# A change to a kernel

A Trainium2 kernel in Tile. Each change is traced through the code before it is run; then its result is given, and at the end why.

## The inputs

From the reference program:

~~~python
D_MODEL = 1024
BATCH = 1
SEQ = 512
DEPTH = 2
MIX_WIDTH = D_MODEL
CONV_A_WIDTH = MIX_WIDTH // 4
DIFF_WIDTH = MIX_WIDTH // 2
CONF_WIDTH = MIX_WIDTH - CONV_A_WIDTH - DIFF_WIDTH
N_DIFF_HEADS = 4
DIFF_HEAD_DIM = DIFF_WIDTH // (2 * N_DIFF_HEADS)
DIFF_V_DIM = 2 * DIFF_HEAD_DIM
SHORT_CONV_K = 3
CONF_CONV_K = 31
ROPE_THETA = 10000.0
Q_BLOCK = 128
FFN_HIDDEN = -(-8 * D_MODEL // (3 * 256)) * 256
RMS_EPS = 1e-6
LN_EPS = 1e-5
IN_SPLITS = [CONV_A_WIDTH, CONV_A_WIDTH, CONV_A_WIDTH,
             DIFF_WIDTH, DIFF_WIDTH, DIFF_WIDTH,
             2 * CONF_WIDTH]
IN_WIDTH = sum(IN_SPLITS)
kernel_name = "hybrid_shortconv_diffattn_conformer"
_drawn_inputs = setup_inputs
def setup_inputs(seed: int = 0) -> dict:
    key = jax.random.key(seed)
    ks = iter(jax.random.split(key, 32))
    f32 = jnp.float32
    def nrm(shape, scale):
        return jax.random.normal(next(ks), shape, f32) * scale
    x = jax.random.normal(next(ks), (BATCH, SEQ, D_MODEL), f32)
    offsets = jax.random.randint(next(ks), (BATCH, 1), 0, 1024, dtype=jnp.int32)
    positions = offsets + jnp.arange(SEQ, dtype=jnp.int32)[None, :]
    return {
        "x": x,
        "positions": positions,
        "mix_norm_g": 1.0 + nrm((DEPTH, D_MODEL), 0.02),
        "w_in": nrm((DEPTH, D_MODEL, IN_WIDTH), D_MODEL ** -0.5),
        "short_conv_w": nrm((DEPTH, SHORT_CONV_K, CONV_A_WIDTH), SHORT_CONV_K ** -0.5),
        "glu_b": nrm((DEPTH, 2 * CONF_WIDTH), 0.02),
        "conf_dw_w": nrm((DEPTH, CONF_CONV_K, CONF_WIDTH), CONF_CONV_K ** -0.5),
        "conf_dw_b": nrm((DEPTH, CONF_WIDTH), 0.02),
        "conf_ln_g": 1.0 + nrm((DEPTH, CONF_WIDTH), 0.02),
        "conf_ln_b": nrm((DEPTH, CONF_WIDTH), 0.02),
        "lam_q1": nrm((DEPTH, DIFF_HEAD_DIM), 0.1),
        "lam_k1": nrm((DEPTH, DIFF_HEAD_DIM), 0.1),
        "lam_q2": nrm((DEPTH, DIFF_HEAD_DIM), 0.1),
        "lam_k2": nrm((DEPTH, DIFF_HEAD_DIM), 0.1),
        "diff_subln_g": 1.0 + nrm((DEPTH, DIFF_V_DIM), 0.02),
        "w_out": nrm((DEPTH, MIX_WIDTH, D_MODEL), MIX_WIDTH ** -0.5),
        "ffn_norm_g": 1.0 + nrm((DEPTH, D_MODEL), 0.02),
        "w_gate": nrm((DEPTH, D_MODEL, FFN_HIDDEN), D_MODEL ** -0.5),
        "w_up": nrm((DEPTH, D_MODEL, FFN_HIDDEN), D_MODEL ** -0.5),
        "w_down": nrm((DEPTH, FFN_HIDDEN, D_MODEL), FFN_HIDDEN ** -0.5),
        "final_norm_g": 1.0 + nrm((D_MODEL,), 0.02),
    }
def setup_inputs(seed=0):
    import zlib
    import numpy as np
    out = dict(_drawn_inputs(seed))
    spreads = {}
    factors = {'glu_b': 5.753,
     'conf_dw_b': 3.065,
     'conf_ln_g': 6.194,
     'conf_ln_b': 6.331,
     'lam_k1': 2.804,
     'diff_subln_g': 4.198,
     'ffn_norm_g': 3.298,
     'final_norm_g': 2.954}
    for name, (base, spread) in spreads.items():
        noise = np.random.default_rng([zlib.crc32(name.encode()), seed]).standard_normal(out[name].shape)
        drawn = base * np.exp(spread * noise) if base else spread * noise
        out[name] = __import__('jax').numpy.asarray(drawn.astype(out[name].dtype))
    for name, factor in factors.items():
        out[name] = (out[name] * factor).astype(out[name].dtype)
    return out
~~~

## The kernel

This version passes the check below.

~~~python
import functools
import math
from contextlib import ExitStack
import numpy as np
import concourse.bass as bass
import concourse.tile as tile
from concourse import mybir
from concourse._compat import with_exitstack
F32 = mybir.dt.float32
F32R = mybir.dt.float32r
I32 = mybir.dt.int32
AF = mybir.ActivationFunctionType
ALU = mybir.AluOpType
AX = mybir.AxisListType
PSUM = bass.MemoryType.PSUM
D = 1024
S = 512
L = 2
P = 128
KC = D // P
FF = 2816
FC = FF // P
FH = FC // 2
HD = 64
K3 = 3
K31 = 31
RMS_EPS = 1e-6
LN_EPS = 1e-5
QS = HD ** -0.5
NEG = -3.0e38
RQ = 0.375 * -0.5
UNITS = 96
KL = 4
FIN_POOL = [[0, 1, 2, 3, 4], [0, 1]]
C_MIXG, C_FFNG, C_SC, C_GLUB, C_DW, C_DWB, C_LNG, C_LNB, C_SUB = 0, 8, 16, 22, 26, 88, 90, 92, 94
C_LAYER = 95
C_FING = L * C_LAYER
C_INV = C_FING + 8
C_MISC = C_INV + 1
NCV = C_MISC + 1
YORDER = [0, 2, 3, 1, 4, 5, 6, 7]
YA, YB, YC = 3, 4, 6
OPEN = 7
DONE = [0, 1, 7, 2, 3, 4, 5, 6]
MAGIC = 12582912.0
TWO_PI = 6.283185307179586
def _parts():
    def cut(v, bits):
        e = math.floor(math.log2(abs(v)))
        q = 2.0 ** (e - bits + 1)
        return math.floor(v / q) * q
    p1 = cut(TWO_PI, 12)
    p2 = cut(TWO_PI - p1, 12)
    p3 = float(np.float32(TWO_PI - p1 - p2))
    return p1, p2, p3
@with_exitstack
def trunk(ctx, tc, xT, pos, wu, cv, lamv, cst, out):
    nc = tc.nc
    V, A, G, T = nc.vector, nc.scalar, nc.gpsimd, nc.tensor
    def pool(name, bufs, **kw):
        return ctx.enter_context(tc.tile_pool(name=name, bufs=bufs, **kw))
    cp = pool("cp", 1)
    pw = pool("pw", 7)
    ph = pool("ph", 8)
    py = pool("py", 4)
    pv = pool("pv", 3)
    pk = pool("pk", 2)
    pt = pool("pt", 6)
    pc = pool("pc", 4)
    pe = pool("pe", 4)
    sm = pool("sm", 4)
    acc = pool("acc", 2, space=PSUM)
    sc = pool("sc", 2, space=PSUM)
    tp = pool("tp", 1, space=PSUM)
    av = pool("av", 1, space=PSUM)
    cvt = cp.tile([P, NCV], F32, name="cvt")
    x = [cp.tile([P, S], F32, name=f"x{k}") for k in range(KC)]
    wraw = {}
    wtiles = {}
    nwt = [0]
    AHEAD = 7 - 1
    lead = [2]
    def load(u):
        if u in wraw or u >= L * UNITS:
            return
        wraw[u] = pw.tile([P, 2, 4 * P], F32, tag="raw", name=f"raw{u}", bufs=3)
        if u:
            eng = G if 4 < u % UNITS < 33 else nc.sync
            eng.dma_start(wraw[u].rearrange("p a b -> p (a b)"), wu[u])
        else:
            for j in range(2):
                nc.sync.dma_start(wraw[u][:, j, :], wu[u, :, 4 * P * j:4 * P * j + 4 * P])
    def prep(i, ahead=True):
        if i >= 2 * L * UNITS or i in wtiles:
            return
        u, half = divmod(i, 2)
        load(u)
        for k in range(1, 2 + half if ahead else 1):
            load(u + k)
        raw = wraw[u][:, half, :]
        t = pw.tile([P, 2, 4 * P], F32R, tag="w", name=f"w{i}")
        wtiles[i] = t
        A.copy(t[:, 0, :], raw)
        if 4 <= u % UNITS < 30 and i % 3:
            A.mul(t[:, 1, :], raw, -1.0)
            G.dma_start(t[:, 1, :], wu[u, :, 4 * P * half:4 * P * half + 4 * P], accum_op=ALU.add)
        else:
            sub = functools.partial(V.tensor_sub, t[:, 1, :], raw, t[:, 0, :].bitcast(F32))
            if ordered[0] and i > 5:
                subs.append(sub)
            else:
                sub()
    subs = []
    ordered = [False]
    def next_half():
        i = nwt[0]
        nwt[0] += 1
        while subs:
            subs.pop(0)()
        for j in range(lead[0] + 1):
            if held and j == lead[0]:
                held.append(i + j)
            else:
                prep(i + j, i + j > 5)
        return wtiles[i]
    held = []
    def release():
        for i in held[1:]:
            prep(i)
        del held[:]
    class Blocks:
        def __init__(self):
            self.n = 4
        def __call__(self):
            if self.n == 4:
                self.t, self.n = next_half(), 0
            c = slice(self.n * P, self.n * P + P)
            self.n += 1
            return self.t[:, 0, c], self.t[:, 1, c]
    block = Blocks()
    def mm3(ps, rh, first, last, w=None):
        hi, lo = w or block()
        T.matmul(ps, lhsT=hi, rhs=rh[:, 0, :], start=first, stop=False)
        T.matmul(ps, lhsT=hi, rhs=rh[:, 1, :], start=False, stop=False)
        T.matmul(ps, lhsT=lo, rhs=rh[:, 0, :], start=False, stop=last)
    def side_by_side(n):
        for k in range(KC - n):
            w = next_half()
            for j in range(4):
                yield k, j, w
        ws = [next_half() for _ in range(n)]
        for j in range(4):
            for k in range(n):
                yield KC - n + k, j, ws[k]
    def four(name):
        ps = [sc.tile([P, 2, S], F32, tag="sc", name=f"{name}{i}") for i in range(2)]
        return [ps[i // 2][:, i % 2, :] for i in range(4)]
    def unit(h, name, ps=None):
        if ps is None:
            ps = acc.tile([P, S], F32, tag="acc", name=name)
        for k in range(KC):
            mm3(ps, h[k], k == 0, k == KC - 1)
        return ps
    consts = {}
    def start():
        nc.sync.dma_start(cvt, cv)
        nc.sync.dma_start(x[0], xT[0])
        load(0)
        nc.sync.dma_start(x[1], xT[1])
        load(1)
        nc.sync.dma_start(x[2], xT[2])
        nc.sync.dma_start(x[3], xT[3])
        load(2)
        nc.sync.dma_start(x[4], xT[4])
        ones_d = cp.tile([P, P], F32, name="ones_d")
        pi = pt.tile([P, P], I32, tag="t", name="posi")
        G.dma_start(pi, pos)
        lv = pt.tile([P, L, 4, HD], F32, tag="t", name="lv")
        G.dma_start(lv, lamv.partition_broadcast(P))
        G.dma_start(ones_d, cst[:, 1, :])
        cs = pt.tile([P, 2, P], F32, tag="t", name="cs")
        G.dma_start(cs, cst[:, 0::2, :])
        warm = sm.tile([P, 1], F32, tag="nm", name="warm")
        V.memset(warm, 0.0)
        A.activation(warm, warm, AF.Sin)
        wz = pt.tile([P, S], mybir.dt.bfloat16, tag="t", name="wz")
        V.memset(wz, 0.0)
        wp = tp.tile([P, S], F32, tag="tp", name="wp")
        for _ in range(10):
            T.matmul(wp, lhsT=wz[:, :P], rhs=wz, start=True, stop=True)
        ones_r = cp.tile([P, P], F32R, name="ones_r")
        idr = cp.tile([P, P], F32R, name="idr")
        maskr = cp.tile([P, P], F32R, name="maskr")
        G.tensor_copy(ones_r, ones_d)
        G.tensor_copy(idr, cs[:, 0, :])
        G.tensor_copy(maskr, cs[:, 1, :])
        consts.update(ones_d=ones_d, ones_r=ones_r, idr=idr, maskr=maskr, ident=idr.bitcast(F32), pi=pi, lv=lv)
    def misc(i):
        return cvt[:, C_MISC + i:C_MISC + i + 1]
    half_pi = misc(0)
    def make_h(k, gcol):
        g = cvt[:, gcol + k:gcol + k + 1]
        h = ph.tile([P, 2, S], F32R, tag="h", name=f"h{k}")
        A.activation(h[:, 0, :], x[k], AF.Copy, scale=g)
        V.scalar_tensor_tensor(h[:, 1, :], x[k], g, h[:, 0, :].bitcast(F32), ALU.mult, ALU.subtract)
        return h
    def add_square(k, run, eng, last=None):
        if run is None:
            run = pt.tile([P, S], F32, tag="t", name="run")
            A.activation(run, x[k], AF.Square)
            return run
        sq = pt.tile([P, S], F32, tag="t", name="sq")
        A.activation(sq, x[k], AF.Square)
        (V if (k == KC - 1 if last is None else last) else eng).tensor_add(run, run, sq)
        return run
    def rsqrt(a, n, key):
        y = sm.tile([P, n], F32, tag=f"rq{key}", name=f"rq{key}", bufs=2)
        t = sm.tile([P, n], F32, tag=f"rt{key}", name=f"rt{key}", bufs=2)
        a2 = sm.tile([P, n], F32, tag=f"ra{key}", name=f"ra{key}", bufs=2)
        V.tensor_scalar(y.bitcast(I32), a.bitcast(I32), -0.5, 1597463007.0, ALU.mult, ALU.add)
        V.tensor_scalar(a2, a, 0.375 ** 2, None, ALU.mult)
        V.tensor_mul(t, a, y)
        V.tensor_mul(t, t, y)
        V.scalar_tensor_tensor(t, t, -10.0 / 3.0, t, ALU.add, ALU.mult)
        V.scalar_tensor_tensor(y, t, 5.0, y, ALU.add, ALU.mult)
        V.tensor_mul(t, a2, y)
        V.tensor_mul(t, t, y)
        V.scalar_tensor_tensor(y, t, -3.0, y, ALU.add, ALU.mult)
        return y
    def scale_of(parts, mul, eps, key, pool, ptag, n=4):
        ps = pool.tile([P, n], F32, tag=ptag, name="ssps")
        for b in range(n):
            for i, t in enumerate(parts):
                T.matmul(ps[:, b:b + 1], lhsT=t[:, b * P:b * P + P], rhs=consts["ones_d"][:, 0:1],
                         start=i == 0, stop=i == len(parts) - 1)
        a = sm.tile([P, n], F32, tag="sca" + key, name="sca", bufs=2)
        V.tensor_scalar(a, ps, mul, eps, ALU.mult, ALU.add)
        y = rsqrt(a, n, key)
        def diag(p, v, dt, tag, eng, **kw):
            dg = p.tile([P, n, P], dt, tag=tag, name="dg", **kw)
            for b in range(n):
                if eng is A:
                    A.activation(dg[:, b, :], consts["ident"], AF.Copy, scale=v[:, b:b + 1])
                else:
                    V.tensor_scalar(dg[:, b, :], consts["ident"], v[:, b:b + 1], None, ALU.mult)
            return dg.rearrange("p a b -> p (a b)")
        V.tensor_scalar(a, y, RQ * D, None, ALU.mult)
        if n < 4:
            dgs = [(diag(pe, a, F32, "at", V, bufs=2), consts["ones_d"])]
        else:
            ah = sm.tile([P, n], F32R, tag="ah" + key, name="ah", bufs=2)
            al = sm.tile([P, n], F32, tag="al" + key, name="al", bufs=2)
            V.tensor_copy(ah, a)
            V.tensor_sub(al, a, ah.bitcast(F32))
            dgs = [(diag(pt, ah.bitcast(F32), F32R, "t", V), consts["ones_r"]), (diag(pt, al, F32R, "t", A), consts["ones_r"])]
        yield y
        pb = pool.tile([P, n * P], F32, tag=ptag, name="rbc")
        for i, (dg, o) in enumerate(dgs):
            T.matmul(pb, lhsT=o, rhs=dg, start=i == 0, stop=i == len(dgs) - 1)
        yield pb
    def make_r(run):
        st = scale_of([run], 1.0, RMS_EPS, "r", tp, "tp")
        y = next(st)
        rT = sm.tile([P, 4], F32, tag="rT", name="rT", bufs=2)
        V.tensor_scalar(rT, y, RQ, None, ALU.mult)
        yield rT
        pb = next(st)
        r = cp.tile([P, S], F32, tag="r", name="r")
        A.copy(r, pb)
        yield r
    def rope_tables():
        p1, p2, p3 = _parts()
        w = pt.tile([P, 3, P], F32, tag="t", name="rt")
        ang, k, kl = (w[:, i, :] for i in range(3))
        kt = pt.tile([P, 3, P], F32R, tag="t", name="kh")
        kh = kt[:, 0, :]
        tab = kt[:, 1:3, :].bitcast(F32)
        cn, sn = tab[:, 0, :], tab[:, 1, :]
        V.tensor_copy(ang, consts["pi"])
        V.tensor_scalar(ang, ang, cvt[:, C_INV:C_INV + 1], None, ALU.mult)
        V.tensor_scalar(k, ang, 1.0 / TWO_PI, MAGIC, ALU.mult, ALU.add)
        V.tensor_scalar(k, k, -MAGIC, None, ALU.add)
        V.tensor_copy(kh, k)
        V.tensor_sub(kl, k, kh.bitcast(F32))
        yield
        for kk, p in ((kh.bitcast(F32), p1), (kl, p1), (kh.bitcast(F32), p2), (kl, p2), (k, p3)):
            V.scalar_tensor_tensor(ang, kk, -p, ang, ALU.mult, ALU.add)
        V.tensor_scalar(ang, ang, 3.1415925, -3.1415925, ALU.min, ALU.max)
        V.scalar_tensor_tensor(kl, ang, -1.0, ang, ALU.mult, ALU.min)
        yield
        A.activation(sn, ang, AF.Sin)
        A.activation(cn, kl, AF.Sin, bias=half_pi)
        dr = tc.dram_tile([32, 2, 4, P], F32, name="tab_dram")
        for b in range(4):
            (G, nc.sync)[b % 2].dma_start(dr[:, :, b, :], tab[32 * b:32 * b + 32, :, :])
        yield dr
    def steps_of(ps, h):
        for k in range(KC):
            mm3(ps, h[k], k == 0, k == KC - 1)
            if k == 2:
                later()
            yield
    pending = []
    def later():
        while pending:
            pending.pop(0)()
    def qk_units(g, kinds, h, cosr, sinr, packs, between):
        for isk in kinds:
            ps = []
            rest = turn_qk(isk, ps, cosr, sinr, packs)
            for i in range(2):
                ps.append(acc.tile([P, S], F32, tag="acc", name="qk"))
                yield from steps_of(ps[i], h)
                between(i)
                next(rest)
    def turn_qk(isk, ps, cosr, sinr, packs):
        t = [pt.tile([P, S], F32, tag="t", name=f"ro{i}") for i in range(4)]
        V.tensor_mul(t[0], ps[0], cosr)
        V.tensor_mul(t[1], ps[0], sinr)
        yield
        V.tensor_mul(t[2], ps[1], sinr)
        V.tensor_mul(t[3], ps[1], cosr)
        V.tensor_sub(t[0], t[0], t[2])
        V.tensor_add(t[1], t[1], t[3])
        if not packs:
            packs += [[pk.tile([P, n, S], F32R, tag=tag, name="p" + tag) for tag, n in (("q", 2), ("k", 4))]
                      for _ in range(2)]
        pending.append(functools.partial(split_and_pack, isk, t, packs))
        yield
    def split_and_pack(isk, t, packs):
        hls = [py.tile([P, 2, S], F32R, tag="yb", name="hl") for _ in range(2)]
        for ab in range(2):
            if isk:
                A.copy(hls[ab][:, 0, :], t[ab])
            else:
                A.mul(hls[ab][:, 0, :], t[ab], QS)
        for ab in range(2):
            o, hl = t[ab], hls[ab]
            if isk:
                V.tensor_sub(hl[:, 1, :], o, hl[:, 0, :].bitcast(F32))
            else:
                V.scalar_tensor_tensor(hl[:, 1, :], o, QS, hl[:, 0, :].bitcast(F32), ALU.mult, ALU.subtract)
        for hh in range(2):
            q, k = packs[hh]
            for ab in range(2):
                hl = hls[ab]
                for m in range(2):
                    src = slice(64 * hh + 32 * m, 64 * hh + 32 * m + 32)
                    for d in range(2):
                        dst = slice(64 * d + 32 * ab, 64 * d + 32 * ab + 32)
                        eng = nc.sync
                        if isk:
                            eng.dma_start(k[dst, 2 * m:2 * m + 2, :].bitcast(F32), hl[src].bitcast(F32))
                        else:
                            eng.dma_start(q[dst, m, :].bitcast(F32), hl[src, d, :].bitcast(F32))
    def values(h, rT, each):
        ws = four("v")
        for n, (k, b, w) in enumerate(side_by_side(1)):
            t = slice(b * P, b * P + P)
            T.matmul(ws[b], lhsT=h[k][:, 0, t], rhs=w[:, 0, :], start=k == 0, stop=False)
            T.matmul(ws[b], lhsT=h[k][:, 0, t], rhs=w[:, 1, :], start=False, stop=False)
            T.matmul(ws[b], lhsT=h[k][:, 1, t], rhs=w[:, 0, :], start=False, stop=k == KC - 1)
            if n == 3:
                later()
            if n % 4 == 3:
                each(n // 4)
        vt = []
        for b in range(4):
            if b % 2 == 0:
                t = pv.tile([P, 2, S], F32, tag="v", name=f"vt{b}")
            A.activation(t[:, b % 2, :], ws[b], AF.Copy, scale=rT[:, b:b + 1])
            vt.append(t[:, b % 2, :])
        return vt
    class Pair:
        def __init__(self, g, packs, vt, nlam, gsub):
            self.g, self.packs, self.vt, self.nlam, self.gsub = g, packs, vt, nlam, gsub
            self.lsum = sm.tile([P, 2, 8], F32, tag="lsum", name="lsum", bufs=2)
            self.ss = sm.tile([P, 8], F32, tag="ss", name="ss", bufs=2)
            self.e, self.at, self.raw = {}, {}, {}
            self.o = None
        def scores(self, b):
            hh, qb = divmod(b, 4)
            q, k = self.packs[hh]
            n = (qb + 1) * P
            qs = slice(qb * P, n)
            ps = sc.tile([P, 2, S], F32, tag="sc", name="ps")
            for m in range(2):
                T.matmul(ps[:, m, :n], lhsT=q[:, m, qs], rhs=k[:, 2 * m, :n], start=True, stop=False)
                T.matmul(ps[:, m, :n], lhsT=q[:, m, qs], rhs=k[:, 2 * m + 1, :n], start=False, stop=False)
                T.matmul(ps[:, m, qs], lhsT=consts["idr"], rhs=consts["maskr"], start=False, stop=True)
            nm = sm.tile([P, 2], F32, tag="nm2", name="nm")
            V.tensor_reduce(nm, ps[:, :, :n], AX.X, ALU.max, negate=True)
            self.e[b] = []
            for m in range(2):
                t = pe.tile([P, S], F32, tag="e", name="e")
                A.activation(t[:, :n], ps[:, m, :n], AF.Exp, bias=nm[:, m:m + 1], accum_out=self.lsum[:, m, b:b + 1])
                self.e[b].append(t)
        def weigh(self, b):
            n = (b % 4 + 1) * P
            e = self.e[b]
            c = sm.tile([P, 1], F32, tag="c", name="c")
            V.reciprocal(c, self.lsum[:, 1, b:b + 1])
            V.tensor_scalar(c, c, self.lsum[:, 0, b:b + 1], self.nlam, ALU.mult, ALU.mult)
            V.scalar_tensor_tensor(e[0][:, :n], e[1][:, :n], c, e[0][:, :n], ALU.mult, ALU.add)
        def turn(self, b):
            n = (b % 4 + 1) * P
            e = self.e.pop(b)[0]
            pT = tp.tile([P, S], F32, tag="tp", name="pT")
            for kb in range(b % 4 + 1):
                ks = slice(kb * P, kb * P + P)
                T.transpose(pT[:, ks], e[:, ks], consts["ident"])
            at = pe.tile([P, S], F32, tag="at", name="at", bufs=2)
            A.copy(at[:, :n], pT[:, :n])
            self.at[b] = at
        def values(self, b):
            hh, qb = divmod(b, 4)
            if qb == 0:
                self.o = av.tile([P, 4, P], F32, tag="av", name="o")
                self.raw[hh] = pe.tile([P, 4, P], F32, tag="os", name="os", bufs=3)
            o = self.o[:, qb, :]
            at = self.at.pop(b)
            es = slice((2 * self.g + hh) * P, (2 * self.g + hh) * P + P)
            for kb in range(qb + 1):
                ks = slice(kb * P, kb * P + P)
                T.matmul(o, lhsT=at[:, ks], rhs=self.vt[kb][:, es], start=kb == 0, stop=kb == qb)
            junk = sm.tile([P, P], mybir.dt.bfloat16, tag="junk", name="junk", bufs=1)
            A.activation(junk, o, AF.Square, accum_out=self.ss[:, b:b + 1])
            A.copy(self.raw[hh][:, qb, :], o)
        def norm(self):
            e1 = sm.tile([P, 8], F32, tag="e1", name="e1", bufs=2)
            l1 = self.lsum[:, 0, :]
            V.scalar_tensor_tensor(e1, l1, RMS_EPS, l1, ALU.mult, ALU.mult)
            V.scalar_tensor_tensor(e1, self.ss, 1.0 / P, e1, ALU.mult, ALU.add)
            y0 = rsqrt(e1, 8, "h")
            for b in range(8):
                o = self.raw[b // 4][:, b % 4, :]
                A.activation(o, o, AF.Copy, scale=y0[:, b:b + 1])
        def finish(self, hh):
            pT = tp.tile([P, S], F32, tag="tp", name="oT")
            for qb in range(4):
                T.transpose(pT[:, qb * P:qb * P + P], self.raw[hh][:, qb, :], consts["ident"])
            y = py.tile([P, 2, S], F32R, tag="yb", name="yb")
            A.activation(y[:, 0, :], pT, AF.Copy, scale=self.gsub)
            V.scalar_tensor_tensor(y[:, 1, :], pT, self.gsub, y[:, 0, :].bitcast(F32), ALU.mult, ALU.subtract)
            return y
    def conf_gate(pp, r, cb):
        ts = []
        for i in range(2):
            t = pt.tile([P, S], F32, tag="t", name="tc1")
            t2 = pt.tile([P, S], F32, tag="t", name="tc2")
            V.tensor_mul(t2, pp[2 * i + 1], r)
            V.tensor_mul(t, pp[2 * i], r)
            A.activation(t2, t2, AF.Sigmoid, bias=cvt[:, cb + C_GLUB + 2 + i:cb + C_GLUB + 3 + i])
            ts.append((t, t2))
        pads = []
        for i, (t, t2) in enumerate(ts):
            pad = pc.tile([P, S], F32, tag="pad", name="pad")
            V.scalar_tensor_tensor(pad, t, cvt[:, cb + C_GLUB + i:cb + C_GLUB + i + 1], t2, ALU.add, ALU.mult)
            pads.append(pad)
        return pads
    def conf_taps(pads, accs, cb):
        for i in range(2):
            pad = pads[i]
            c = cb + C_DW + 31 * i + K31 - 1
            a = pc.tile([P, S], F32, tag="pad", name="acc")
            accs.append(a)
            V.tensor_scalar(a, pad, cvt[:, c:c + 1], cvt[:, cb + C_DWB + i:cb + C_DWB + i + 1], ALU.mult, ALU.add)
            yield
            for d in range(1, K31):
                V.scalar_tensor_tensor(a[:, d:], pad[:, :S - d], cvt[:, c - d:c - d + 1], a[:, d:], ALU.mult, ALU.add)
                yield
    def conf_out(accs, cb):
        s = pt.tile([P, S], F32, tag="t", name="lns")
        V.tensor_add(s, accs[0], accs[1])
        yield
        mu = tp.tile([P, S], F32, tag="tp", name="mu")
        T.matmul(mu, lhsT=consts["ones_d"], rhs=s, start=True, stop=True)
        sq = []
        for i in range(2):
            V.scalar_tensor_tensor(accs[i], mu, -4.0, accs[i], ALU.mult, ALU.add)
            t = pt.tile([P, S], F32, tag="t", name="lnsq")
            A.activation(t, accs[i], AF.Square)
            sq.append(t)
        V.tensor_add(sq[0], sq[0], sq[1])
        yield
        st = scale_of([sq[0]], 4.0, LN_EPS, "ln", tp, "tp")
        next(st)
        yield
        rb = next(st)
        ys = []
        for i in range(2):
            y = py.tile([P, 2, S], F32R, tag="ya", name="yc")
            ys.append(y)
            V.tensor_mul(accs[i], accs[i], rb)
            A.activation(accs[i], accs[i], AF.Silu, scale=cvt[:, cb + C_LNG + i:cb + C_LNG + i + 1],
                         bias=cvt[:, cb + C_LNB + i:cb + C_LNB + i + 1])
            A.copy(y[:, 0, :], accs[i])
            V.tensor_sub(y[:, 1, :], accs[i], y[:, 0, :].bitcast(F32))
        yield ys
    def short_units(i, h, r, r2, cb, y):
        def wt(d):
            c = cb + C_SC + 3 * i + K3 - 1 - d
            return cvt[:, c:c + 1]
        def new(name):
            return acc.tile([P, S], F32, tag="acc", name=name)
        ps = new("ax")
        yield from steps_of(ps, h)
        t = pt.tile([P, S], F32, tag="t", name="tx")
        V.tensor_mul(t, ps, r2)
        ps = new("ac")
        yield from steps_of(ps, h)
        V.tensor_mul(t, ps, t)
        a = pt.tile([P, S], F32, tag="t", name="sacc")
        A.activation(a, t, AF.Copy, scale=wt(0))
        def rest():
            for d in range(1, K3):
                V.scalar_tensor_tensor(a[:, d:], t[:, :S - d], wt(d), a[:, d:], ALU.mult, ALU.add)
            V.tensor_mul(a, a, r)
        pending.append(rest)
        ps = new("ab")
        yield from steps_of(ps, h)
        V.tensor_mul(a, ps, a)
        ya = py.tile([P, 2, S], F32R, tag="ya", name="ya")
        A.copy(ya[:, 0, :], a)
        V.tensor_sub(ya[:, 1, :], a, ya[:, 0, :].bitcast(F32))
        y[i] = ya
    def mixing(l, h, run, each):
        ordered[0] = True
        cb = l * C_LAYER
        y = [None] * 8
        pq = [acc.tile([P, S], F32, tag="acc", name="qk") for _ in range(2)]
        pp = four("cc")
        def six(k):
            for ps in pq + pp:
                mm3(ps, h[k], k == 0, k == KC - 1)
        if l == 0:
            start()
            hs = []
            def chunk(k):
                h.append(make_h(k, C_MIXG))
                if k:
                    hs.append(add_square(k - 1, hs[-1] if hs else None, V, True))
            rt = rope_tables()
            next(rt), next(rt)
            prep(0, False)
            chunk(0)
            prep(1, False)
            chunk(1)
            tab = next(rt)
            state["tab"] = tab
            lam = lambdas()
            for k in range(6):
                lead[0] = (1, 2, 2, 3, 3, 3)[k]
                six(k)
                if k < 3:
                    nc.sync.dma_start(x[k + 5], xT[k + 5])
                chunk(k + 2)
                if k == 1:
                    next(lam)
            hs.append(add_square(KC - 1, hs[-1], V, True))
            run = hs[-1]
            lead[0] = AHEAD - 1
        else:
            for k in range(6):
                six(k)
        tab = state["tab"]
        mr = make_r(run)
        rT = next(mr)
        cosr = pt.tile([P, S], F32, tag="cosr", name="cosr", bufs=1)
        sinr = pt.tile([P, S], F32, tag="sinr", name="sinr", bufs=1)
        for i, t in enumerate((cosr, sinr)):
            for q in range(4):
                (G, nc.sync)[i].dma_start(t[32 * q:32 * q + 32, :], tab[:, i].rearrange("j b t -> j (b t)"))
        six(6)
        lead[0] = AHEAD
        r = next(mr)
        for t in (cosr, sinr):
            V.tensor_mul(t, t, r)
        six(7)
        packs = [[], []]
        rest = turn_qk(False, pq, cosr, sinr, packs[0])
        next(rest), next(rest)
        pads = conf_gate(pp, r, cb)
        later()
        accs = []
        taps = conf_taps(pads, accs, cb)
        def tap(n):
            for _ in range(n):
                next(taps, None)
        for _ in qk_units(0, (True,), h, cosr, sinr, packs[0], lambda n: tap((2, 4)[n])):
            pass
        if l == 0:
            state["lam"] = next(lam)
        else:
            ex = sm.tile([P, 1], F32, tag="nm", name="ex")
            A.activation(ex, cvt[:, 0:1], AF.Exp, scale=0.0)
        nlam, gsub = (v[l] for v in state["lam"])
        vt = values(h, rT, lambda n: tap(3))
        def fills():
            yield from qk_units(1, (False, True), h, cosr, sinr, packs[1], lambda n: None)
            r2 = pt.tile([P, S], F32, tag="cosr", name="r2", bufs=1)
            V.tensor_mul(r2, r, r)
            later()
            for i in range(2):
                yield from short_units(i, h, r, r2, cb, y)
            two = []
            for dc in range(OPEN):
                if dc < 2:
                    od.append(acc.tile([P, S], F32, tag="acc", name=f"od{dc}"))
                elif dc < 6:
                    if dc % 2 == 0:
                        two.append(sc.tile([P, 2, S], F32, tag="sc", name=f"od{dc}"))
                    od.append(two[-1][:, dc % 2, :])
                else:
                    od.append(av.tile([P, S], F32, tag="av", name="od6"))
                yield from grow(dc, 0, YA)
        od = []
        def grow(dc, a, b):
            for k in range(a, b):
                mm3(od[dc], y[YORDER[k]], k == 0, k == KC - 1)
                yield
        def grown(*a):
            for _ in grow(*a):
                pass
        filler = fills()
        def fill(n):
            for _ in range(n):
                next(filler, None)
        pairs = [Pair(0, packs[0], vt, nlam, gsub)]
        def slot(now, taps, also=None):
            blocks.append(now)
            before, first = blocks[-2], blocks[-3]
            if now:
                now[0].scores(now[1])
            held.append(None)
            fill(2)
            if first:
                first[0].values(first[1])
            if before:
                before[0].turn(before[1])
            release()
            tap(taps)
            if now:
                now[0].weigh(now[1])
            fill(2)
            if also:
                also()
        blocks = [None, None]
        fill(4)
        for b in range(8):
            slot((pairs[0], b), 1)
        pairs.append(Pair(1, packs[1], vt, nlam, gsub))
        def head(hh):
            def run():
                y[2 + hh] = pairs[hh // 2].finish(hh % 2)
            return run
        for also in (None, pairs[0].norm, None, head(0)):
            slot(None, 2, also)
        for b in range(8):
            slot((pairs[1], b), (0, 2, 2, 2, 2, 2, 0, 2)[b], None if b else head(1))
        slot(None, K31 * 2)
        ln = conf_out(accs, cb)
        slot(None, 0, lambda: next(ln))
        pairs[1].norm()
        fill(2)
        next(ln)
        fill(5)
        next(ln)
        fill(K31)
        y[4] = pairs[1].finish(0)
        for dc in range(OPEN):
            grown(dc, YA, YB)
            if dc == 2:
                y[5] = pairs[1].finish(1)
        y[6], y[7] = next(ln)
        for dc in range(OPEN):
            grown(dc, YB, YC)
        for dc in DONE:
            if dc < OPEN:
                grown(dc, YC, KC)
            else:
                od.append(acc.tile([P, S], F32, tag="acc", name="od7"))
                grown(dc, 0, KC)
            each(dc, od[dc])
        ordered[0] = False
        while subs:
            subs.pop(0)()
    def stream(ins, each):
        n = len(ins)
        for dc in range(KC):
            ps = acc.tile([P, S], F32, tag="acc", name="od")
            for k in range(n):
                mm3(ps, ins[k], k == 0, k == n - 1)
            each(dc, ps)
    def last_down(acts):
        NA = KC - 6
        H = S // 2
        run = pt.tile([P, S], F32, tag="t", name="run")
        for dc in range(KC):
            n = FH if dc < NA else FH - KL
            ps = acc.tile([P, S], F32, tag="acc", name="od")
            for k in range(n):
                mm3(ps, acts[k], k == 0, k == n - 1)
            V.tensor_add(x[dc], x[dc], ps)
            if dc == 0:
                A.activation(run, x[dc], AF.Square)
            elif dc < NA:
                sq = pt.tile([P, S], F32, tag="t", name="sq")
                A.activation(sq, x[dc], AF.Square)
                G.tensor_add(run, run, sq)
        last = [[block() for _ in range(KL)] for _ in range(6)]
        outs = [ph.tile([P, 2, S], F32, tag="h", name=f"fo{i}") for i in range(KC // 2)]
        g = [cvt[:, C_FING + k:C_FING + k + 1] for k in range(KC)]
        rb = []
        for i in range(2):
            cs = slice(i * H, i * H + H)
            for j in range(6):
                p, tag = ((acc, "acc"), (sc, "sc"))[j % 2]
                q = p.tile([P, H], F32, tag=tag, name="ol")
                for k in range(KL):
                    hi, lo = last[j][k]
                    rh = acts[FH - KL + k]
                    T.matmul(q, lhsT=hi, rhs=rh[:, 0, cs], start=k == 0, stop=False)
                    T.matmul(q, lhsT=hi, rhs=rh[:, 1, cs], start=False, stop=False)
                    T.matmul(q, lhsT=lo, rhs=rh[:, 0, cs], start=False, stop=k == KL - 1)
                t = x[NA + j][:, cs]
                V.tensor_add(t, t, q)
                sq = pe.tile([P, H], F32, tag="e", name="sqh")
                A.activation(sq, t, AF.Square)
                if j < 5:
                    V.tensor_add(run[:, cs], run[:, cs], sq)
            st = scale_of([run[:, cs], sq], 1.0, RMS_EPS, f"f{i}", tp, "tp", n=2)
            next(st)
            rb.append(next(st))
        for i in range(2):
            cs = slice(i * H, i * H + H)
            r = pt.tile([P, H], F32, tag="t", name="rf")
            A.copy(r, rb[i])
            for k in range(KC):
                o = outs[k // 2][:, k % 2, cs]
                A.activation(o, x[k][:, cs], AF.Copy, scale=g[k])
                if k in FIN_POOL[i]:
                    G.tensor_mul(o, o, r)
                else:
                    V.tensor_mul(o, o, rb[i])
                if k % 2:
                    nc.sync.dma_start(out[k - 1:k + 1, :, cs].rearrange("k p t -> p k t"), outs[k // 2][:, :, cs])
    def lambdas():
        lv = consts["lv"]
        lp = pt.tile([P, L, 2, HD], F32, tag="t", name="lp")
        V.tensor_mul(lp, lv[:, :, 0:2, :], lv[:, :, 2:4, :])
        la = sm.tile([P, L, 2], F32, tag="la", name="la", bufs=1)
        V.tensor_reduce(la, lp, AX.X, ALU.add)
        yield
        A.activation(la, la, AF.Exp)
        nlams, gsubs = [], []
        for l in range(L):
            lam_init = 0.8 - 0.6 * math.exp(-0.3 * l)
            nlam = sm.tile([P, 1], F32, tag=f"nlam{l}", name="nlam", bufs=1)
            V.tensor_sub(nlam, la[:, l, 0:1], la[:, l, 1:2])
            V.tensor_scalar(nlam, nlam, lam_init, -1.0, ALU.add, ALU.mult)
            gsub = sm.tile([P, 1], F32, tag=f"gsub{l}", name="gsub", bufs=1)
            c = l * C_LAYER + C_SUB
            V.tensor_scalar(gsub, cvt[:, c:c + 1], (1.0 - lam_init) * RQ, None, ALU.mult)
            nlams.append(nlam)
            gsubs.append(gsub)
        yield nlams, gsubs
    run = None
    h = []
    state = {}
    for l in range(L):
        cb = l * C_LAYER
        st = {"run": None, "h": [None] * KC}
        def after_mix(dc, ps):
            V.tensor_add(x[dc], x[dc], ps)
            st["h"][dc] = make_h(dc, cb + C_FFNG)
            st["run"] = add_square(dc, st["run"], G, dc == DONE[-1])
        with tc.manual_schedule():
            mixing(l, h, run, after_mix)
        h = [st["h"][dc] for dc in DONE]
        r = None
        run2 = st["run"]
        st = {"run": None, "h": []}
        def add_only(dc, ps):
            V.tensor_add(x[dc], x[dc], ps)
        def half_two(dc, ps):
            V.tensor_add(x[dc], x[dc], ps)
            if l + 1 < L:
                st["h"].append(make_h(dc, cb + C_LAYER + C_MIXG))
            st["run"] = add_square(dc, st["run"], G)
        for half in range(2):
            acts = []
            for f in range(FH):
                if r is None:
                    mr = make_r(run2)
                    next(mr)
                    r = next(mr)
                gp = unit(h, "gp")
                if f % 2 == 0:
                    ups = sc.tile([P, 2, S], F32, tag="sc", name="up")
                up = unit(h, "up", ups[:, f % 2, :])
                t = pt.tile([P, S], F32, tag="t", name="tg")
                V.tensor_mul(t, gp, r)
                A.activation(t, t, AF.Silu)
                G.tensor_mul(t, t, r)
                a = (py if f < 8 else pv).tile([P, 2, S], F32R, tag=("yb", "ya", "v")[f // 4], name="act")
                V.tensor_mul(t, up, t)
                A.copy(a[:, 0, :], t)
                V.tensor_sub(a[:, 1, :], t, a[:, 0, :].bitcast(F32))
                acts.append(a)
            if half and l == L - 1:
                last_down(acts)
            else:
                stream(acts, half_two if half else add_only)
        h = st["h"]
        run = st["run"]
def _units(w_in, w_out, w_gate, w_up, w_down):
    res = []
    for l in range(L):
        wi = w_in[l].reshape(KC, P, -1)
        u = []
        def cols(idx):
            u.append(wi[:, :, idx].transpose(1, 0, 2).reshape(P, KC * P))
        def rng(o):
            return np.arange(o, o + P)
        def qk(base, g, ab):
            hh, m, j = np.meshgrid(np.arange(2), np.arange(2), np.arange(32), indexing="ij")
            return (base + m * 256 + (2 * g + hh) * 64 + ab * 32 + j).ravel()
        def pair(base, g):
            for ab in range(2):
                cols(qk(base, g, ab))
        six = [qk(768, 0, 0), qk(768, 0, 1), rng(2304), rng(2560), rng(2304 + P), rng(2560 + P)]
        b = np.stack([wi[:, :, i] for i in six], axis=1).reshape(-1, 8, P, P)
        u.extend(b.transpose(0, 2, 1, 3).reshape(-1, P, 8 * P))
        pair(1280, 0)
        for i in range(4):
            u.append(wi[2 * i:2 * i + 2, :, 1792:2304].transpose(1, 0, 2).reshape(P, 2 * S))
        pair(768, 1)
        pair(1280, 1)
        for i in range(2):
            cols(rng(512 + P * i))
            cols(rng(256 + P * i))
            cols(rng(P * i))
        def blocks(w, ks):
            b = w.reshape(-1, P, KC, P)[ks]
            b = b.transpose(2, 0, 1, 3).reshape(-1, 8, P, P)
            u.extend(b.transpose(0, 2, 1, 3).reshape(-1, P, 8 * P))
        b = w_out[l].reshape(KC, P, KC, P)[YORDER].transpose(2, 0, 1, 3)
        b = np.concatenate([v.reshape(-1, P, P) for v in
                            [b[:OPEN, :YA], b[:OPEN, YA:YB], b[:OPEN, YB:YC]] + [b[dc, YC if dc < OPEN else 0:] for dc in DONE]])
        u.extend(b.reshape(-1, 8, P, P).transpose(0, 2, 1, 3).reshape(-1, P, 8 * P))
        wg = w_gate[l].reshape(KC, P, FF)[DONE]
        wp = w_up[l].reshape(KC, P, FF)[DONE]
        for half in range(2):
            for f in range(half * FH, half * FH + FH):
                for w in (wg, wp):
                    u.append(w[:, :, f * P:f * P + P].transpose(1, 0, 2).reshape(P, KC * P))
            ks = list(range(half * FH, half * FH + FH))
            if half and l == L - 1:
                b = w_down[l].reshape(FC, P, KC, P)[ks].transpose(2, 0, 1, 3)
                b = np.concatenate([v.reshape(-1, P, P) for v in (b[:KC - 6], b[KC - 6:, :FH - KL], b[KC - 6:, FH - KL:])])
                u.extend(b.reshape(-1, 8, P, P).transpose(0, 2, 1, 3).reshape(-1, P, 8 * P))
            else:
                blocks(w_down[l], ks)
        res.extend(u)
    assert len(res) == L * UNITS
    return np.ascontiguousarray(np.stack(res))
def kernel(x, positions, mix_norm_g, w_in, short_conv_w, glu_b, conf_dw_w, conf_dw_b,
           conf_ln_g, conf_ln_b, lam_q1, lam_k1, lam_q2, lam_k2, diff_subln_g, w_out,
           ffn_norm_g, w_gate, w_up, w_down, final_norm_g):
    import concourse.bacc as bacc
    from concourse.bass_utils import run_bass_kernel_spmd
    f = np.float32
    def a(v):
        return np.asarray(v)
    def col(v):
        return a(v).reshape(-1, P).T
    cvs = []
    for l in range(L):
        cvs += [col(mix_norm_g[l]), col(ffn_norm_g[l])]
        cvs += [a(short_conv_w[l])[:, i * P:i * P + P].T for i in range(2)]
        cvs += [col(glu_b[l])]
        cvs += [a(conf_dw_w[l])[:, i * P:i * P + P].T for i in range(2)]
        cvs += [col(conf_dw_b[l]), col(conf_ln_g[l]), col(conf_ln_b[l]), col(diff_subln_g[l])]
    cvs += [col(final_norm_g)]
    inv = f(1.0) / (10000.0 ** (np.arange(0, HD, 2) / HD)).astype(f)
    cvs += [np.tile(inv, 4).reshape(P, 1)]
    cvs += [np.full((P, 1), v, f) for v in (math.pi / 2,)]
    cvs = np.ascontiguousarray(np.concatenate(cvs, axis=1))
    assert cvs.shape == (P, NCV), cvs.shape
    tri = np.where(np.arange(P)[None, :] <= np.arange(P)[:, None], 0.0, NEG)
    cst = np.stack([np.eye(P), np.full((P, P), 1.0 / D), tri], axis=1).astype(f)
    arrays = {
        "xT": np.ascontiguousarray(a(x).reshape(S, D).T.reshape(KC, P, S)),
        "pos": np.ascontiguousarray(np.repeat(a(positions).reshape(4, 1, P), 32, axis=1).reshape(P, P)),
        "wu": _units(a(w_in), a(w_out), a(w_gate), a(w_up), a(w_down)),
        "cv": cvs,
        "lamv": np.ascontiguousarray(np.stack([a(lam_q1), a(lam_q2), a(lam_k1), a(lam_k2)], axis=1)),
        "cst": cst,
    }
    nc = bacc.Bacc("TRN2", target_bir_lowering=False, num_devices=1)
    args = [nc.dram_tensor(n, v.shape, mybir.dt.from_np(v.dtype), kind="ExternalInput").ap()
            for n, v in arrays.items()]
    args.append(nc.dram_tensor("yT", (KC, P, S), F32, kind="ExternalOutput").ap())
    with tile.TileContext(nc, schedule_with_timeline_sim=True) as tc:
        trunk(tc, *args)
    r = run_bass_kernel_spmd(nc, [arrays], core_ids=[0])
    return np.ascontiguousarray(np.asarray(r.results[0]["yT"]).reshape(D, S).T).reshape(1, S, D)
~~~

## The check

Each version is built for the chip and then run in the instruction-level simulator with its race detector on. The run must end, and the outputs must be finite and agree with the reference within bounds. A version can fail by a data race, a semaphore race, a deadlock, NaN or inf, wrong values, a read of memory that it has not written, or a refusal by the build. The simulator fills memory that was never written with NaN and refuses most reads of bytes that still belong to an earlier tile. Tile gives a tile its slot at its first write; tiles of one tag take their slots in the order in which the code first writes them, while other ready work may be reordered; a deadlock over slots is found when the kernel is built.

## Change 1, to the kernel above

~~~diff
--- before.py
+++ after.py
@@ -60,12 +60,13 @@
     def pool(name, bufs, **kw):
         return ctx.enter_context(tc.tile_pool(name=name, bufs=bufs, **kw))
     cp = pool("cp", 1)
-    pw = pool("pw", 7)
+    pw = pool("pw", 6)
     ph = pool("ph", 8)
     py = pool("py", 4)
     pv = pool("pv", 3)
     pk = pool("pk", 2)
-    pt = pool("pt", 6)
+    pr = pool("pr", 2)
+    pt = pool("pt", 5)
     pc = pool("pc", 4)
     pe = pool("pe", 4)
     sm = pool("sm", 4)
@@ -78,7 +79,7 @@
     wraw = {}
     wtiles = {}
     nwt = [0]
-    AHEAD = 7 - 1
+    AHEAD = 6 - 1
     lead = [2]
     def load(u):
         if u in wraw or u >= L * UNITS:
@@ -155,9 +156,8 @@
     def four(name):
         ps = [sc.tile([P, 2, S], F32, tag="sc", name=f"{name}{i}") for i in range(2)]
         return [ps[i // 2][:, i % 2, :] for i in range(4)]
-    def unit(h, name, ps=None):
-        if ps is None:
-            ps = acc.tile([P, S], F32, tag="acc", name=name)
+    def unit(h, name, pool=None):
+        ps = (pool or acc).tile([P, S], F32, tag="sc" if pool else "acc", name=name)
         for k in range(KC):
             mm3(ps, h[k], k == 0, k == KC - 1)
         return ps
@@ -328,7 +328,7 @@
         pending.append(functools.partial(split_and_pack, isk, t, packs))
         yield
     def split_and_pack(isk, t, packs):
-        hls = [py.tile([P, 2, S], F32R, tag="yb", name="hl") for _ in range(2)]
+        hls = [pr.tile([P, 2, S], F32R, tag="hl", name="hl") for _ in range(2)]
         for ab in range(2):
             if isk:
                 A.copy(hls[ab][:, 0, :], t[ab])
@@ -528,11 +528,15 @@
         ordered[0] = True
         cb = l * C_LAYER
         y = [None] * 8
-        pq = [acc.tile([P, S], F32, tag="acc", name="qk") for _ in range(2)]
+        packs = [[], []]
+        pq = [acc.tile([P, S], F32, tag="acc", name="qk") for _ in range(2)] if l == 0 else []
         pp = four("cc")
-        def six(k):
-            for ps in pq + pp:
-                mm3(ps, h[k], k == 0, k == KC - 1)
+        def chunks(ks):
+            for k in ks:
+                w = next_half() if l else None
+                for j, ps in enumerate(pq + pp):
+                    c = slice(j * P, j * P + P)
+                    mm3(ps, h[k], k == 0, k == KC - 1, w and (w[:, 0, c], w[:, 1, c]))
         if l == 0:
             start()
             hs = []
@@ -546,12 +550,11 @@
             chunk(0)
             prep(1, False)
             chunk(1)
-            tab = next(rt)
-            state["tab"] = tab
+            state["tab"] = next(rt)
             lam = lambdas()
             for k in range(6):
                 lead[0] = (1, 2, 2, 3, 3, 3)[k]
-                six(k)
+                chunks([k])
                 if k < 3:
                     nc.sync.dma_start(x[k + 5], xT[k + 5])
                 chunk(k + 2)
@@ -561,8 +564,7 @@
             run = hs[-1]
             lead[0] = AHEAD - 1
         else:
-            for k in range(6):
-                six(k)
+            chunks(range(6))
         tab = state["tab"]
         mr = make_r(run)
         rT = next(mr)
@@ -571,15 +573,15 @@
         for i, t in enumerate((cosr, sinr)):
             for q in range(4):
                 (G, nc.sync)[i].dma_start(t[32 * q:32 * q + 32, :], tab[:, i].rearrange("j b t -> j (b t)"))
-        six(6)
+        chunks([6] if l == 0 else [6, 7])
         lead[0] = AHEAD
         r = next(mr)
-        for t in (cosr, sinr):
-            V.tensor_mul(t, t, r)
-        six(7)
-        packs = [[], []]
-        rest = turn_qk(False, pq, cosr, sinr, packs[0])
-        next(rest), next(rest)
+        if l == 0:
+            for t in (cosr, sinr):
+                V.tensor_mul(t, t, r)
+            chunks([7])
+            rest = turn_qk(False, pq, cosr, sinr, packs[0])
+            next(rest), next(rest)
         pads = conf_gate(pp, r, cb)
         later()
         accs = []
@@ -587,7 +589,12 @@
         def tap(n):
             for _ in range(n):
                 next(taps, None)
-        for _ in qk_units(0, (True,), h, cosr, sinr, packs[0], lambda n: tap((2, 4)[n])):
+        if l:
+            for t in (cosr, sinr):
+                V.tensor_mul(t, t, r)
+            for _ in qk_units(0, (False,), h, cosr, sinr, packs[0], lambda n: None):
+                pass
+        for _ in qk_units(0, (True,), h, cosr, sinr, packs[0], lambda n: tap((1, 4)[n])):
             pass
         if l == 0:
             state["lam"] = next(lam)
@@ -603,16 +610,8 @@
             later()
             for i in range(2):
                 yield from short_units(i, h, r, r2, cb, y)
-            two = []
-            for dc in range(OPEN):
-                if dc < 2:
-                    od.append(acc.tile([P, S], F32, tag="acc", name=f"od{dc}"))
-                elif dc < 6:
-                    if dc % 2 == 0:
-                        two.append(sc.tile([P, 2, S], F32, tag="sc", name=f"od{dc}"))
-                    od.append(two[-1][:, dc % 2, :])
-                else:
-                    od.append(av.tile([P, S], F32, tag="av", name="od6"))
+            for dc in range(2):
+                od.append(acc.tile([P, S], F32, tag="acc", name=f"od{dc}"))
                 yield from grow(dc, 0, YA)
         od = []
         def grow(dc, a, b):
@@ -646,7 +645,6 @@
             if also:
                 also()
         blocks = [None, None]
-        fill(4)
         for b in range(8):
             slot((pairs[0], b), 1)
         pairs.append(Pair(1, packs[1], vt, nlam, gsub))
@@ -662,11 +660,13 @@
         ln = conf_out(accs, cb)
         slot(None, 0, lambda: next(ln))
         pairs[1].norm()
-        fill(2)
-        next(ln)
-        fill(5)
-        next(ln)
-        fill(K31)
+        two = [sc.tile([P, 2, S], F32, tag="sc", name=f"od{i}") for i in range(2)]
+        od += [two[i // 2][:, i % 2, :] for i in range(4)]
+        od.append(av.tile([P, S], F32, tag="av", name="od6"))
+        for dc in range(2, OPEN):
+            grown(dc, 0, YA)
+            if dc in (2, 4):
+                next(ln)
         y[4] = pairs[1].finish(0)
         for dc in range(OPEN):
             grown(dc, YA, YB)
@@ -795,10 +795,7 @@
                     mr = make_r(run2)
                     next(mr)
                     r = next(mr)
-                gp = unit(h, "gp")
-                if f % 2 == 0:
-                    ups = sc.tile([P, 2, S], F32, tag="sc", name="up")
-                up = unit(h, "up", ups[:, f % 2, :])
+                gp, up = unit(h, "gp"), unit(h, "up", sc)
                 t = pt.tile([P, S], F32, tag="t", name="tg")
                 V.tensor_mul(t, gp, r)
                 A.activation(t, t, AF.Silu)
@@ -829,9 +826,15 @@
         def pair(base, g):
             for ab in range(2):
                 cols(qk(base, g, ab))
-        six = [qk(768, 0, 0), qk(768, 0, 1), rng(2304), rng(2560), rng(2304 + P), rng(2560 + P)]
-        b = np.stack([wi[:, :, i] for i in six], axis=1).reshape(-1, 8, P, P)
-        u.extend(b.transpose(0, 2, 1, 3).reshape(-1, P, 8 * P))
+        cidx = np.concatenate([rng(2304), rng(2560), rng(2304 + P), rng(2560 + P)])
+        if l == 0:
+            cidx = np.concatenate([qk(768, 0, 0), qk(768, 0, 1), cidx])
+            b = wi[:, :, cidx].reshape(KC, P, 6, P).transpose(0, 2, 1, 3).reshape(-1, 8, P, P)
+            u.extend(b.transpose(0, 2, 1, 3).reshape(-1, P, 8 * P))
+        else:
+            for i in range(4):
+                u.append(wi[2 * i:2 * i + 2][:, :, cidx].transpose(1, 0, 2).reshape(P, 2 * S))
+            pair(768, 0)
         pair(1280, 0)
         for i in range(4):
             u.append(wi[2 * i:2 * i + 2, :, 1792:2304].transpose(1, 0, 2).reshape(P, 2 * S))
~~~

### Trace

1. The diff, hunk by hunk.
   - Pools: `pw` goes 7→6 and `pt` 6→5, and a new pool `pr` has 2 bufs. `AHEAD` goes 6→5.
   - `unit` gets a pool argument, so "up" takes a whole "sc" slot.
   - `hls` moves from tag "yb" to `pr` tag "hl".
   - `six` becomes `chunks`. Layer 1 reads only four conformer columns per half-tile, and the first q pair moves to `qk_units`.
   - The rope scaling is split by layer, and the taps go to `(1, 4)`.
   - The filler opens only `od0` and `od1`, `fill(4)` is dropped, and `od2`..`od6` open after the slots.
   - `_units` packs layer 1 differently.

2. Does SBUF still fit?
   - Largest tags in bytes: `cp` 800+16384+4·512+2048 = 21280; `pw` 6·4096+3·4096 = 36864; `ph` 32768; `py` 32768; `pv` 12288; `pk` 24576; `pr` 8192; `pt` 5·2048+2·2048 = 14336; `pc` 8192; `pe` 8192+4096+6144 = 18432. The sum is 209696.
   - `sm`, with every tile rounded to 32 bytes, comes to about 2592, giving 212288.
   - The Trainium skill's SBUF page gives about 208 KiB usable, which is 212992. It fits with a few hundred bytes spare.

3. Do the layer 1 weights match their use?
   - The host gives four units `wi[2i:2i+2][:, :, cidx]`, laid out as [P, 2 chunks, 512]. The device takes one half per chunk k and slices `j*P`. `pp` order 2304, 2560, 2432, 2688 equals `cidx`.
   - Then `pair(768, 0)` gives two units, read by `qk_units(0, (False,), ...)`.
   - That is six units, as in layer 0, where 48 blocks make six, so the `UNITS` assert holds. `block.n` is 4 at each direct `next_half()`, since each earlier group is a multiple of four blocks.

4. Are six "w" slots enough?
   - `lead` 5 keeps i..i+5, which is six tiles. Half i-1 has had its last matmul issued before `next_half` is called.
   - `last_down` holds 24 blocks, i.e. halves 378..383, exactly six. The 64 blocks before them are 16 halves, so alignment is right.
   - At most one half is held per `release()`, because two fills advance at most two blocks.

5. Does the filler finish?
   - Yields: 32 (qk) + 48 (short) + 6 (od0, od1) = 86.
   - Slots: 8+4+8+1+1 = 22, four fills each, so 88. It finishes.
   - The od part starts after yield 80, i.e. after 20 slots. `y[2]` is set in slot 12 and `y[3]` in slot 13, so both exist.
   - `packs[1]` is complete at the 33rd next, in slot 9. Pair 1 first reads it in slot 13.

6. Output order and `ln`.
   - `od` becomes acc, acc, four sc halves, av: indices 0..6. The blocks for `[:OPEN, :YA]` are consumed in dc order.
   - `next(ln)` runs in the slot, at dc 2, at dc 4 and for `y[6], y[7]`, matching four yields.
   - The single "tp" slot sees mu, ssps, oT, oT, rbc, each consumed before the next first write.
   - "sc" is free because no scores remain.

7. Does the new "hl" tag hold? Two tiles are written per `split_and_pack`, and the DMAs reading them are issued in the same call. The next call only waits on those DMAs. No cycle here.

8. Tag "t" with five slots, early layer 0.
   - `start()` writes posi, lv, cs, wz. posi lives until `V.tensor_copy(ang, consts["pi"])`, lv until `next(lam)`.
   - "rt" is the fifth. "kh" takes the slot of cs, wz or posi, all finished. "run" makes lv, rt, kh, run: four live.
   - The tables' DMAs end rt and kh before chunk 2. No excess up to here.

9. Tag "t" after `chunks([7])` in layer 0. Before it, `r = next(mr)` has used the two dg tiles, and run was read by the sum matmuls. Zero are live.
   - `turn_qk(False, pq, ...)`, advanced twice, writes `t[0]`..`t[3]`. `t[2]` and `t[3]` end with the sub and add.
   - `t[0]` and `t[1]` are captured in `pending.append(functools.partial(split_and_pack, isk, t, packs))`. Two are live.
   - `pads = conf_gate(pp, r, cb)` comes next. Trip i=0 writes t2 and t: four live. Trip i=1 writes t2 with `V.tensor_mul(t2, pp[2 * i + 1], r)`: five live. Then `V.tensor_mul(t, pp[2 * i], r)` needs a sixth.

10. Can any of the five be released before that write?
    - The four gate tiles are read by the `pad` instruction of the second loop, after the whole first loop; only three of the four are yet written.
    - `t[0]` and `t[1]` are last read by `V.scalar_tensor_tensor(hl[:, 1, :], o, QS, ...)` inside `later()`, which stands after `conf_gate`.
    - Both releasing instructions are VectorE instructions later in the code than the one that waits, and VectorE's queue is strict FIFO by the Trainium skill's TensorE page. In code order the sixth write waits on instructions behind itself. With six slots it fitted exactly.

11. Could the scheduler move ready work forward? Outside a fixed order, `split_and_pack` could be pulled ahead, since `hls` has its own slots. But `mixing` runs under `with tc.manual_schedule():`. The `pending`, `held` and `subs` lists, which hand-place instructions on the queues, only make sense if code order is kept there. The body of `manual_schedule` is not printed, which leaves some doubt.

12. Layer 1 and the rest of "t". Layer 1 runs `conf_gate` with nothing pending: four live. `qk_units` holds at most four, since `later()` at k == 2 packs before the next turn. `conf_out` needs two squares, then sum plus two dg tiles. Short units add two. None exceeds five.

13. Weighing. Weights, order, fills, banks and space close. The one fault is the six live "t" tiles over five slots in layer 0, which under code order is a wait cycle on every schedule and would be found at the build. The forecast is a deadlock over pool slots, with the remaining chance resting on `manual_schedule` allowing `split_and_pack` or the first `pad` to move ahead.

Verdict before the run: it deadlocks (chance of passing: 22 in 100).

### Result

The version deadlocked.

~~~text
DeadlockException: Deadlock detected!
Tile tc1_522 (needed by I-525, InstTensorTensor from kernel.py::452) is waiting for a slot of tag 't' of pool 'pt' (bufs=5); all of that tag's slots are held by ro0_503, ro1_504, tc1_517, tc2_518, tc2_523.
Tile raw11_597 (needed by I-598, InstDMACopy from kernel.py::90) is waiting for a slot of tag 'raw' of pool 'pw' (bufs=3); all of that tag's slots are held by raw10_555, raw7_366, raw9_483.
Tile w21_654 (needed by I-655, InstTensorCopy from kernel.py::104) is waiting for a slot of tag 'w' of pool 'pw' (bufs=6); all of that tag's slots are held by w15_485, w16_487, w17_557, w18_573, w19_599, w20_615.
If the tiles on a line above must be live at the same time, raise bufs= for their tag or give some of them another tag.
  line 908, in kernel: with tile.TileContext(nc, schedule_with_timeline_sim=True) as tc:
~~~

## Trying a fix

Steps 9 and 10 found this: the waiting tc1_522 is the sixth "t" tile, and ro0_503, ro1_504, tc1_517, tc2_518 and tc2_523 hold the five slots. The raw11_597 and w21_654 lines likely follow from it. The repair must run `later()` before `conf_gate`; a sixth 2048-byte slot exceeds step 2's budget.

~~~diff
--- before.py
+++ after.py
@@ -583,6 +583,6 @@
             rest = turn_qk(False, pq, cosr, sinr, packs[0])
             next(rest), next(rest)
+        later()
         pads = conf_gate(pp, r, cb)
-        later()
         accs = []
         taps = conf_taps(pads, accs, cb)
~~~

With `later()` first, `split_and_pack` ends ro0 and ro1 before the gate writes its four tiles, so at most four of five "t" slots are live. Its "hl" and pack tiles are free then, and layer 1 has nothing pending there. Remaining risk is what the deadlock hid: the two-slot "hl" tag behind the pair 1 pack DMAs. This closes on paper, so a pass is likely. Chance of passing: 85 in 100.

The patched version passed the check.

The pass confirms that packing before the gate removes the wait cycle, and that neither "hl" nor SBUF fails the check; the patched version was not run on a chip. The patch cures the fault by reordering two lines. It gives up starting the gate before the split, so the gate's VectorE work in layer 0 now queues behind the split's subtractions. No line of the change is undone, and the printed code shows no second place to mend. The try said that the repair must run `later()` before `conf_gate`, which is too strong. By the same count, writing each `pad` in the first loop, right after its sigmoid, would also keep at most four "t" tiles live, because the first two gate tiles would end before the next two are written. That form was not run.

## Why change 1 failed

The deciding rule is that a write which needs a slot must not wait on a releasing read that itself waits on that write. Here a fixed order closes the cycle, because it places the releasing VectorE reads behind the waiting write on the same engine. The count of two rotated tiles plus four gate tiles comes from the code; the message confirms that the build did not move the releasing work forward. The kernel before the change had the same order of `conf_gate` and `later()`, protected by `pt = pool("pt", 6)`.

On a chip. The build stops while the instructions are being ordered, so no program exists and nothing reaches a chip.

The trace in hindsight. Steps 9 and 10 decided it, and both hold: one by its count, the other by naming the releasing instructions.

Step 8 has one false detail: "The tables' DMAs end rt and kh". The DMAs read `tab`, which lies in kh; rt is last read by the two `AF.Sin` activations on `ang` and `kl`. Its count of four stands.

Step 11 rested on the unprinted body of `manual_schedule`. The first result settles that doubt for this place: neither `split_and_pack` nor the first `pad` was moved ahead to release a slot. The pass of the patched version agrees with the totals of step 2, 209696 bytes plus 2592, and with the 86 yields against 88 fills of step 5.

To carry over. When a pool loses a slot under a fixed schedule, count the live tiles of the tag at each write, including those held by deferred closures such as `pending`. Where the count exceeds the slots, check that the releasing read of some held tile can run without the write that needs the slot. It must not stand behind that write in its own engine's order, nor depend on work on any engine that does. A releasing read that stands later in the code on another engine is no fault by that alone.
